# A change to a kernel

A Trainium2 kernel in raw Bass. Each change is traced through the code before it is run; then its result is given, and at the end why.

## The inputs

From the reference program:

~~~python
D_MODEL = 1024
BATCH = 1
SEQ = 512
DEPTH = 2
N_EVEN = (DEPTH + 1) // 2
N_ODD = DEPTH // 2
NSA_HEADS = 8
HEAD_DIM = 64
KV_GROUPS = 2
HEADS_PER_GROUP = NSA_HEADS // KV_GROUPS
N_BRANCH = 3
CMP_BLOCK = 32
CMP_STRIDE = 16
CMP_HIDDEN = 128
SEL_BLOCK = 64
SEL_TOPK = 8
WINDOW = 512
Q_BLOCK = 128
FORCE_BONUS = 1e4
NEG = -1e30
POOL_WIDTH = D_MODEL // 2
POOL_WINDOWS = (2, 4, 8, 16)
POOL_GROUPS = len(POOL_WINDOWS)
POOL_GROUP_DIM = POOL_WIDTH // POOL_GROUPS
NSA_WIDTH = NSA_HEADS * HEAD_DIM
KV_WIDTH = KV_GROUPS * HEAD_DIM
GATE_WIDTH = NSA_HEADS * N_BRANCH
IN_WIDTH = NSA_WIDTH + N_BRANCH * 2 * KV_WIDTH + GATE_WIDTH + POOL_WIDTH
MIX_WIDTH = NSA_WIDTH + POOL_WIDTH
CONV_WIDTH = 31
FFN_HIDDEN = -(-8 * D_MODEL // (3 * 256)) * 256
DEPTH_2 = 1
GLA_HEADS = 4
GLA_DK = 64
GLA_DV = 128
GLA_QK_DIM = GLA_HEADS * GLA_DK
GLA_V_DIM = GLA_HEADS * GLA_DV
GATE_RANK = 16
GATE_NORMALIZER = 16.0
CHUNK = 64
CONV_DIM = 512
CONV_WIDTH_2 = 3
IN_DIM = sum(IN_SPLITS)
def setup_inputs(seed=0):
    out = dict(first_inputs(seed))
    for name, value in second_inputs(seed + 1).items():
        if name != "x":
            out[name + "_2"] = value
    return out
def setup_inputs(seed=0):
    import zlib
    import numpy as np
    out = dict(_drawn_inputs(seed))
    spreads = {}
    factors = {'cmp_pos_k': 8.0,
     'conv_b_pw1': 3.768,
     'conv_ln_b': 4.489,
     'conv_b_pw2': 2.701,
     'b_gate_2': 3.8,
     'gn_g_2': 3.755,
     'ln3_g_2': 27.76}
    for name, (base, spread) in spreads.items():
        noise = np.random.default_rng([zlib.crc32(name.encode()), seed]).standard_normal(out[name].shape)
        drawn = base * np.exp(spread * noise) if base else spread * noise
        out[name] = __import__('jax').numpy.asarray(drawn.astype(out[name].dtype))
    for name, factor in factors.items():
        out[name] = (out[name] * factor).astype(out[name].dtype)
    return out
~~~

## The kernel

This version passes the check below. Parts that the changes do not touch are left out, as marked.

~~~python
from contextlib import ExitStack
import concourse.bass as bass
from concourse import mybir
F32 = mybir.dt.float32
F32R = mybir.dt.float32r
ALU = mybir.AluOpType
ACT = mybir.ActivationFunctionType
AXX = mybir.AxisListType.X
P = 128
S = 512
TB = S // P
D = 1024
KD = D // P
SLOT = 2048
NH, GR, HPG, DH = 8, 2, 4, 64
NCMP = 31
NCP = 32
FH = 2816
KF = FH // P
KHALF = KF // 2
IN1 = 1816
CONV = 31
CPAD = CONV - 1
PPAD = 16
CH = 64
NCH = S // CH
GH, GDK, GDV = 4, 64, 128
LEVELS = (32, 16, 8, 4, 2, 1)
PHASES = [
# ... lines 30 to 41 left out
NPANEL, NTILE = _n, _t
PARAMS = [("mix_norm", 16), ("ffn_norm", 16), ("final_norm", 8), ("ln1_g_2", 8), ("ln2_g_2", 8), ("ln3_g_2", 8),
          ("lnf_g_2", 8), ("pool_scale", 4), ("conv_b_pw1", 16), ("conv_b_dw", 8), ("conv_ln_g", 8),
          ("conv_ln_b", 8), ("conv_b_pw2", 8), ("b_gate_2", 2), ("gn_g_2", 1)]
COL = {}
# ... lines 47 to 54 left out
NORMS = [COL["mix_norm"], COL["ffn_norm"], COL["mix_norm"] + 8, COL["ffn_norm"] + 8, COL["final_norm"],
# ... lines 56 to 58 left out
OFF = {3: 0, 2: 512, 0: 896, 1: 1024}
class Chain:
    def __init__(self, eng, sem):
        self.eng, self.sem, self.base, self.j = eng, sem, 0, 0
    def link(self, ins):
        ins.then_inc(self.sem, 1)
        self.j += 1
        self.eng.wait_ge(self.sem, self.base + self.j)
    def loop(self, i, per):
        self.before = self.base + self.j
        self.base, self.j, self.per = i * per + self.before, 0, per
    def done(self, count):
        assert self.j == self.per, self.j
        self.base, self.j = self.before + count * self.per, 0
def program(nc, t):
    ctx = ExitStack()
    with ctx:
        def sb(name, shape, dt=F32):
            return ctx.enter_context(nc.sbuf_tensor(name, shape, dt))
        sems = {}
        def sem(name):
            if name not in sems:
                sems[name] = ctx.enter_context(nc.semaphore(name))
            return sems[name]
# ... lines 83 to 100 left out
        def region(parts):
            got = []
            with ExitStack() as r:
                for name, shape, dt in parts:
                    got.append(r.enter_context(nc.sbuf_tensor(name, shape, dt)))
            return got
# ... lines 107 to 142 left out
        ps = [ctx.enter_context(nc.psum_tensor(f"ps{i}", [P, S], F32)) for i in range(8)]
# ... lines 144 to 146 left out
        def bank(tile):
            return ps[tile % 4]
        block = ctx.enter_context(nc.Block())
        @block.sync
        def _(sp):
            def load(n, slot, halves):
                if not (isinstance(n, int) and n < 2):
                    sp.wait_ge(split_done, n - 1)
                for dst, src in halves:
                    sp.dma_start(dst, src).then_inc(raw_full[slot], 16)
            def slot8(s):
                return raw[:, s].rearrange("p (k j c) -> p k j c", k=KD, j=2)
            def cols256(w, c0, s):
                v = w.rearrange("(k p) n -> p k n", p=P)
                r = raw[:, s].rearrange("p (k c) -> p k c", k=KD)
                return [(r[:, 0:4, :], v[:, 0:4, c0]), (r[:, 4:8, :], v[:, 4:8, c0])]
            def pair(w, c0, c1, s):
                v = w.rearrange("(k p) n -> p k n", p=P)
                r = slot8(s)
                return [(r[:, :, 0, :], v[:, :, c0]), (r[:, :, 1, :], v[:, :, c1])]
            def straight(name, count, halves):
                for i in range(count):
                    n = N0[name] + i
                    load(n, n % 2, halves(i, n % 2))
            def looped(name, count, halves):
                with sp.Fori(0, count // 2) as i:
                    for j in range(2):
                        n = N0[name] + j
                        load(2 * i + n, n % 2, halves(2 * i + j, n % 2))
# ... lines 176 to 197 left out
            def ffn(up, dn, wg, wu, wd, off):
                looped(up, KF, lambda i, s: pair2(wg, bass.ds(i * 128, 128), wu, bass.ds(off + i * 128, 128), s))
                wdv = wd.rearrange("(h k p) n -> p h k n", p=P, h=2)
                r = [raw[:, s, 0:KHALF * P].rearrange("p (k c) -> p k c", k=KHALF) for s in range(2)]
                n = N0[dn]
                with sp.Fori(0, KD) as m:
                    for h in range(2):
                        s = (n + h) % 2
                        load(2 * m + n + h, s, [
                            (r[s][:, 0:6, :], wdv[:, h, 0:6, bass.ds(m * P, P)]),
                            (r[s][:, 6:KHALF, :], wdv[:, h, 6:KHALF, bass.ds(m * P, P)])])
            def pair2(wa, c0, wb, c1, s):
                r = slot8(s)
                return [(r[:, :, 0, :], wa.rearrange("(k p) n -> p k n", p=P)[:, :, c0]),
                        (r[:, :, 1, :], wb.rearrange("(k p) n -> p k n", p=P)[:, :, c1])]
            ffn("up1", "dn1", t["ffn_w_gate"][0], t["ffn_w_up"][0], t["ffn_w_down"][0], 0)
            w = t["conv_w_pw1"][0]
            looped("pw1", 8, lambda i, s: pair(w, bass.ds(i * 128, 128), bass.ds(i * 128 + D, 128), s))
            looped("pw2", 4, lambda i, s: cols256(t["conv_w_pw2"][0], bass.ds(i * 256, 256), s))
            ffn("up2", "dn2", t["ffn_w_gate"][1], t["ffn_w_up"][1], t["ffn_w_down"][1], 0)
            w2 = t["w_in_2"][0]
            straight("qk2", 2, lambda i, s: cols256(w2, bass.ds(256 * i, 256), s))
            straight("v2", 2, lambda i, s: cols256(w2, bass.ds(512 + 256 * i, 256), s))
            straight("g2", 2, lambda i, s: cols256(w2, bass.ds(1024 + 256 * i, 256), s))
            straight("glr", 1, lambda i, s: [
                (slot8(s)[:, a:a + 4, 0, 0:16], w2.rearrange("(k p) n -> p k n", p=P)[:, a:a + 4, 1536:1552])
                for a in (0, 4)])
            straight("cb2", 2, lambda i, s: cols256(w2, bass.ds(1552 + 256 * i, 256), s))
            looped("ccx", 4, lambda i, s: pair(w2, bass.ds(i * 128 + 2064, 128), bass.ds(i * 128 + 2576, 128), s))
            looped("mix2", 4, lambda i, s: cols256(t["w_out_2"][0], bass.ds(i * 256, 256), s))
            ffn("up3", "dn3", t["w_gate_upffn_2"][0], t["w_gate_upffn_2"][0], t["w_down_2"][0], FH)
            def ple(i, s):
                r = raw[:, s, 0:1280].rearrange("p (k c) -> p k c", c=P)
                return [(r[:, 0:8], t["w_ple_gate_2"][0].rearrange("(k p) n -> p k n", p=P)[:, :, bass.ds(i * P, P)]),
                        (r[:, 8:10], t["w_ple_proj_2"][0].rearrange("(k p) n -> p k n", p=P)[:, :, bass.ds(i * P, P)])]
# ... lines 233 to 238 left out
        def _(pool):
# ... lines 240 to 264 left out
            own = Chain(pool, sem("pool_seq"))
            def stage(u, r, g, first):
                if not first:
                    pool.wait_ge(sem("s_ready"), u - 1)
                    pool.wait_ge(sem("nmax_ready"), u - 1)
                h = slice(g * DH, (g + 1) * DH)
                own.link(pool.tensor_copy(slope_st[:, g:g + 1], slopes[:, bass.ds(r + g * HPG, 1)]))
                own.link(pool.tensor_copy(q_st[h, :], q_sb[h, bass.ds(r, 1), :]))
                pool.tensor_tensor(biast[:, g, :], dist[:, :], slope_st[:, g:g + 1].broadcast_to([P, S]), ALU.mult)\
                    .then_inc(sem("staged"), 1)
            def stage_rest(b):
                with pool.Fori(0, HPG - 1) as r:
                    own.loop(r, 2 * GR)
                    for g in range(GR):
                        stage(2 * r + (8 * b + g + 2), r + 1, g, False)
                    own.done(HPG - 1)
            pool.wait_ge(bank_free, T0["q"] + 8)
            for g in range(GR):
                stage(g, 0, g, True)
            for gi in range(4):
                pool.wait_ge(bank_free, T0["u"] + gi + 5)
                src, lo, w = up[:, gi], 0, 2 << gi
                for lev in range(gi + 1):
# ... lines 288 to 291 left out
                    src = dst
                pool.tensor_scalar(src[:, PPAD + w:], src[:, PPAD + w:], 1.0 / w, None, ALU.mult)
                own.link(pool.tensor_tensor(src[:, PPAD:PPAD + w], src[:, PPAD:PPAD + w], pinv[:, 0:w], ALU.mult))
                pool.tensor_tensor(up[:, gi, PPAD:], src[:, PPAD:], up[:, gi, PPAD:], ALU.subtract)\
# ... lines 296 to 298 left out
            for g in range(GR):
                stage(8 + g, 0, g, False)
            stage_rest(1)
            pool.wait_ge(bank_free, T0["qk2"] + 4)
# ... lines 303 to 312 left out
        def _(act):
            seq = Chain(act, sem("act_seq"))
            def hi(n, i=0):
                act.wait_ge(raw_full[n % 2], 32 * i + 32 * (n // 2 + 2))
                if n >= 2:
                    act.wait_ge(panel_done, 2 * i + (n - 1))
                act.activation(whi[:, n % 2], raw[:, n % 2], ACT.Copy).then_inc(hi_done, 1)
            def square(q, k, src, kk=None):
                if q or k >= 2:
                    act.wait_ge(sem("sq_added"), k + (8 * q - 1))
                act.activation(sq[:, (k if kk is None else kk) % 2], src, ACT.Square).then_inc(sem("sq_ready"), 1)
            def cast(dst, src, name, scale=1.0):
                act.activation(dst, src, ACT.Copy, scale=scale).then_inc(sem(name), 1)
            def gain(q, k):
                return par[:, bass.ds(NORMS[q] + k, 1)]
            def root(q):
                act.wait_ge(sem("sumsq"), q + 1)
                act.activation(rstd[:, :], ps[4][:, :], ACT.Sqrt, bias=(eps5 if q == LN else eps6)[:, :],
                               scale=1.0 / D).then_inc(sem("std_ready"), 1)
            hi(0)
            act.wait_ge(sem("consts_set"), 1)
            for k in range(2):
                act.wait_ge(sem("setup_copied"), k + 1)
                square(MIX, k, x[:, k])
            act.wait_ge(sem("setup_copied"), KD + 1)
            for k in range(KD):
                cast(act_hi[:, k], x[:, k], f"xhi{MIX}", gain(MIX, k))
                if k >= 2:
                    square(MIX, k, x[:, k])
            root(MIX)
            for name, count, _ in PHASES[:4]:
                for i in range(count):
                    hi(N0[name] + i + 1)
            hi(N0["gate"] + 1)
            act.wait_ge(bank_free, T0["gate"] + 5)
            act.activation(gsig, t1[0:24, 0], ACT.Sigmoid).then_inc(sem("gate_sig"), 1)
            for i in range(2):
                hi(N0["u"] + i + 1)
            for j, name in enumerate(("ck", "cv")):
                act.wait_ge(sem("cmp_set"), j + 1)
                if j:
                    act.wait_ge(panel_done, N0["cv"])
                cast(cmp_hi[:, :, :], cmpf[:, :, :], "cmp_hi")
                hi(N0[name] + 1)
                act.wait_ge(bank_free, T0[name] + 5)
                act.activation(ghid[:, j], t1[:, j, 0:62], ACT.Gelu_apprx_tanh).then_inc(sem("ghid_ready"), 1)
            act.wait_ge(sem("c_shifted"), 1)
            act.activation(s_sb[:, 0, 0:1024], s_sb[:, 0, 0:1024], ACT.Exp).then_inc(sem("c_exp"), 1)
            act.wait_ge(sem("c_pv"), 2)
            act.activation(acc[:, 1], ps[1][:, :], ACT.Copy)
            act.wait_ge(sem("c_pv"), 4)
            act.activation(acc[:, 3], ps[3][:, :], ACT.Copy).then_inc(sem("pt_a"), 1)
            def exps(u, g):
                act.wait_ge(sem("nmax_ready"), u + 1)
                for qb in range(TB):
                    w = (qb + 1) * P
                    e = s_sb[:, g, OFF[qb]:OFF[qb] + w]
                    ins = act.activation(e, e, ACT.Exp, bias=nmx[:, g, qb:qb + 1], accum_out=sm[:, g, qb:qb + 1])
                ins.then_inc(sem("p_ready"), 1)
            def copy_pt(u):
                act.wait_ge(sem("pt_ready"), 3 * u + 1)
                act.wait_ge(sem("pv_ready"), u + 1)
                act.activation(pt[:, 0:512], ps[6][:, :], ACT.Copy).then_inc(sem("pt_a"), 1)
                act.wait_ge(sem("pt_ready"), 3 * u + 3)
                act.activation(pt[:, 1024:1280], ps[6][:, 0:256], ACT.Copy).then_inc(sem("pt_a"), 1)
            for b in range(2):
                for g in range(GR):
                    exps(8 * b + g, g)
                with act.Fori(0, HPG - 1) as r:
                    for g in range(GR):
                        copy_pt(2 * r + (8 * b + g))
                        exps(2 * r + (8 * b + g + 2), g)
                for g in range(GR):
                    copy_pt(8 * b + 6 + g)
            for gi in range(4):
                act.wait_ge(sem("d_ready"), gi + 1)
                cast(act_hi[:, 4 + gi], up[:, gi, PPAD:], "d_hi")
            hi(N0["pool"] + 1)
            for k in range(4):
                act.wait_ge(sem("oT_ready"), k + 1)
                cast(act_hi[:, k], ps[4 + k][:, :], "o_hi")
            for gi in range(4):
                act.wait_ge(bank_free, T0["pool"] + gi + 5)
                cast(act_hi[:, 4 + gi], t1[:, gi % 2], "y_hi")
            def late(q, name, extra=None):
                for i in range(4):
                    hi(N0[name] + i + 1)
                    for k in (2 * i, 2 * i + 1):
                        act.wait_ge(bank_free, T0[name] + k + 5)
                        square(q, k, x[:, k])
                act.wait_ge(panel_done, N0[name] + 4)
                for k in range(KD):
                    cast(act_hi[:, k], x[:, k], f"xhi{q}", gain(q, k))
            late(FFN1, "mix")
            def ffn(f, q, up_, dn, qn):
                root(q)
                with act.Fori(0, KF // 2) as i:
                    for j in range(2):
                        hi(N0[up_] + j + 1, i)
                        act.wait_ge(bank_free, 4 * i + (T0[up_] + 2 * j + 5))
                        act.activation(t3[:, j], t1[:, j], ACT.Silu).then_inc(sem("silu_ready"), 1)
                        act.wait_ge(sem("hidden_set"), 2 * i + (KF * f + j + 1))
                        cast(hid_hi[:, bass.ds(2 * i + j, 1), :], t1[:, j], "hidden_hi")
                with act.Fori(0, 2) as i:
                    for j in range(4):
                        for h in range(2):
                            hi(N0[dn] + 2 * j + h + 1, 4 * i)
                        act.wait_ge(bank_free, 4 * i + (T0[dn] + j + 5))
                        square(qn, 4 * i + j, x[:, bass.ds(4 * i + j, 1), :], j)
                        if qn != FINAL:
                            cast(act_hi[:, bass.ds(4 * i + j, 1), :], x[:, bass.ds(4 * i + j, 1), :],
                                 f"xhi{qn}", gain(qn, 4 * i + j))
            ffn(0, FFN1, "up1", "dn1", CONVIN)
            root(CONVIN)
            with act.Fori(0, 4) as i:
                for j in range(2):
# ... lines 429 to 481 left out
            for h in range(GH):
                act.wait_ge(sem("go_sum"), h + 1)
                act.wait_ge(sem("go_rstd"), h) if h else None
                act.activation(t3[:, h % 2], ps[h][:, :], ACT.Sqrt, bias=eps6[:, :], scale=1.0 / GDV)\
                    .then_inc(sem("go_std"), 1)
# ... lines 487 to 497 left out
            def ple(i, j, more):
                if more:
                    hi(N0["ple"] + j + 1, i)
                act.wait_ge(bank_free, 4 * i + (T0["ple"] + 2 * j + 5))
                act.activation(t3[:, j], t1[:, j], ACT.Sigmoid).then_inc(sem("ple_sig"), 1)
                act.wait_ge(sem("ple_x"), 2 * i + (j + 1))
                square(OUT, 2 * i + j, x[:, bass.ds(2 * i + j, 1), :], j)
            with act.Fori(0, 3) as i:
                for j in range(2):
                    ple(i, j, True)
            ple(3, 0, True)
            ple(3, 1, False)
            root(OUT)
        @block.tensor
        def _(pe):
            def mm3(out, lhs, rhs, start, stop):
                pe.matmul(out, lhs[0], rhs[0], start=start, stop=False)
                pe.matmul(out, lhs[0], rhs[1], start=False, stop=False)
                return pe.matmul(out, lhs[1], rhs[0], start=False, stop=stop)
            def slot(n, k, width=256, c0=0):
                a = slice(k * width + c0, k * width + c0 + P)
                return whi[:, n % 2, a], wlo[:, n % 2, a]
            def act_k(k):
                return act_hi[:, k], act_lo[:, k]
            def tile(T, i4, lhs, rhs, ks, sig, start=True, stop=True, act_wait=None):
                if start:
                    pe.wait_ge(bank_free, i4 + (T + 1))
                for k in ks:
                    if act_wait:
                        pe.wait_ge(sem(act_wait), k + 1)
                    ins = mm3(bank(T)[:, :], lhs(k), rhs(k), start and k == ks[0], stop and k == ks[-1])
                ins.then_inc(sig, 1)
            def panel2(name, j, i=0, lhs=None, act_wait=None, after=None):
                n, T = N0[name] + j, T0[name] + 2 * j
                pe.wait_ge(split_done, 2 * i + (n + 1))
                for c in range(2):
                    f = lhs(n, c) if lhs else (lambda k: slot(n, k, 256, c * P))
                    tile(T + c, 4 * i, f, act_k, range(KD), panel_done if c else tile_done,
                         act_wait=act_wait if c == 0 else None)
                    if c == 0 and after:
                        after()
            def sumsq(q):
                pe.wait_ge(sem("sq_added"), 8 * q + 8)
                pe.matmul(ps[4][:, :], ones[:, :], sqacc[:, :], start=True, stop=True).then_inc(sem("sumsq"), 1)
            pe.wait_ge(sem("ident_in"), 16)
            pe.wait_ge(sem("x_in"), 16 * TB)
# ... lines 544 to 555 left out
            for i in range(2):
                panel2("q", i, act_wait=f"act{MIX}" if i == 0 else None,
                       after=(lambda: sumsq(MIX)) if i == 0 else None)
            panel2("kvc", 0)
            for br, name in enumerate(("kvs", "kvw")):
# ... lines 561 to 566 left out
            pe.wait_ge(split_done, n + 1)
            tile(T0["gate"], 0, lambda k: slot(n, k), act_k, range(KD), panel_done)
            panel2("u", 0)
            pe.wait_ge(sem("gate_sig"), 1)
            for b in range(TB):
                ins = pe.transpose(ps[7][:, b * 24:(b + 1) * 24], gsig[:, b * P:(b + 1) * P], ident[0:24, 0:24])
            ins.then_inc(sem("gT_ready"), 1)
            panel2("u", 1)
            for j, name in enumerate(("ck", "cv")):
                n, T = N0[name], T0[name]
                pe.wait_ge(split_done, n + 1)
                pe.wait_ge(sem("cmp_lo"), j + 1)
                pe.wait_ge(bank_free, T + 1)
                for k in range(16):
                    ins = mm3(bank(T)[:, 0:62], slot(n, k, P), (cmp_hi[:, k], cmp_lo[:, k]), k == 0, k == 15)
                ins.then_inc(panel_done, 1)
                pe.wait_ge(sem("ghid_ready"), j + 1)
                pe.wait_ge(sem("att_consts"), 16 * 7)
                if j == 0:
                    pe.matmul(ps[4][0:DH, 0:62], w2c[:, 0], ghid[:, 0], start=True, stop=True)\
                        .then_inc(sem("kcmp_ready"), 1)
                else:
                    for g in range(GR):
                        ins = pe.matmul(ps[5][0:NCMP, g * DH:(g + 1) * DH], ghid[:, 1, g * NCMP:(g + 1) * NCMP],
                                        w2c[:, 1], start=True, stop=True)
                    ins.then_inc(sem("vcmp_ready"), 1)
            pe.wait_ge(sem("kbd_ready"), 1)
            pe.wait_ge(sem("vbd_ready"), 1)
            pe.wait_ge(bank_free, T0["pool"] + 4)
            for b in range(TB):
                for r in range(HPG):
                    out = ps[b // 2][:, (b % 2) * 256:(b % 2 + 1) * 256].rearrange("p (g r n) -> p g r n", g=GR, r=HPG)
                    ins = pe.matmul(out[:, :, r, :], q_sb[:, r, b * P:(b + 1) * P], kbd[:, :],
                                    start=True, stop=True)
            ins.then_inc(sem("c_scores"), 1)
            pe.wait_ge(sem("c_probs"), 1)
            for g in range(GR):
                for b in range(TB):
                    ins = pe.transpose(ps[6 + g][:, b * P:(b + 1) * P],
                                       s_sb[:, 0, b * 256 + g * P:b * 256 + (g + 1) * P], ident[:, :])
            ins.then_inc(sem("c_pT"), 1)
            pe.wait_ge(sem("c_pT_copied"), 1)
            for b in range(TB):
                for g in range(GR):
                    ins = pe.matmul(ps[b][:, g * 256:(g + 1) * 256], pc_t[:, g, b * P:(b + 1) * P], vbd[:, g],
                                    start=True, stop=True)
                ins.then_inc(sem("c_pv"), 1)
            def scores(u, b, g):
                pe.wait_ge(sem("staged"), u + 1)
                h = slice(g * DH, (g + 1) * DH)
                for qb, bk, c in ((3, 0, 0), (2, 1, 0), (0, 1, 384), (1, 2, 0)):
                    ins = pe.matmul(ps[3 * g + bk][:, c:c + (qb + 1) * P], q_st[h, qb * P:(qb + 1) * P],
                                    k_sb[h, b, 0:(qb + 1) * P], start=True, stop=True)
                ins.then_inc(sem("s_ready"), 1)
            def output(u, b, g):
                def pT(kb, bk, c):
                    for qb in range(kb, TB):
                        o = OFF[qb] + kb * P
                        ins = pe.transpose(ps[bk][:, c + (qb - kb) * P:c + (qb - kb + 1) * P],
                                           s_sb[:, g, o:o + P], ident[:, :])
                    return ins
                pe.wait_ge(sem("p_ready"), u + 1)
                pe.wait_ge(sem("pt_a"), 2 * u + 1)
                pT(0, 6, 0).then_inc(sem("pt_ready"), 1)
                pe.wait_ge(sem("pv_out"), u + 1)
                pT(1, 7, 0)
                pT(3, 7, 384).then_inc(sem("pt_ready"), 1)
                pe.wait_ge(sem("pt_a"), 2 * u + 2)
                pT(2, 6, 0).then_inc(sem("pt_ready"), 1)
                pe.wait_ge(sem("pt_v"), u + 1)
                pe.wait_ge(sem("pt_a"), 2 * u + 3)
                start_of = {0: 0, 1: 512, 3: 896, 2: 1024}
                for qb in range(TB):
                    for kb in range(qb + 1):
                        o = start_of[kb] + (qb - kb) * P
                        ins = pe.matmul(ps[7][:, qb * DH:(qb + 1) * DH], pt[:, o:o + P],
                                        v_tm[:, b, kb, g * DH:(g + 1) * DH], start=kb == 0, stop=kb == qb)
                ins.then_inc(sem("pv_ready"), 1)
            pe.wait_ge(sem("c_done"), 1)
            pe.wait_ge(sem("pt_a"), 1)
            for b in range(2):
                for g in range(GR):
                    scores(8 * b + g, b, g)
                with pe.Fori(0, HPG - 1) as r:
                    for g in range(GR):
                        output(2 * r + (8 * b + g), b, g)
                        scores(2 * r + (8 * b + g + 2), b, g)
                for g in range(GR):
                    output(8 * b + 6 + g, b, g)
            n = N0["pool"]
            pe.wait_ge(split_done, n + 1)
            for gi in range(4):
                pe.wait_ge(sem("d_lo"), gi + 1)
                pe.wait_ge(bank_free, T0["pool"] + gi + 1)
                ins = mm3(bank(T0["pool"] + gi)[:, :], slot(n, gi, P), act_k(4 + gi), True, True)
            ins.then_inc(panel_done, 1)
            pe.wait_ge(sem("pv_out"), 17)
            for k in range(4):
                for b in range(TB):
                    ins = pe.transpose(ps[4 + k][:, b * P:(b + 1) * P], acc[:, b, k * P:(k + 1) * P], ident[:, :])
                ins.then_inc(sem("oT_ready"), 1)
            pe.wait_ge(sem("o_lo"), 4)
            pe.wait_ge(sem("y_lo"), 4)
            with pe.Fori(0, 2) as i:
                for j in range(2):
                    panel2("mix", j, i)
            def ffn(f, q, up_, dn):
                panel2(up_, 0, act_wait=f"act{q}", after=lambda: sumsq(q))
                panel2(up_, 1)
                with pe.Fori(1, KF // 2) as i:
                    for j in range(2):
                        panel2(up_, j, i)
                n, T = N0[dn], T0[dn]
                with pe.Fori(0, 2) as i:
                    for j in range(4):
                        for h in range(2):
                            m = n + 2 * j + h
                            pe.wait_ge(split_done, 8 * i + (m + 1))
                            pe.wait_ge(sem("hidden_lo"), KF * f + KHALF * (h + 1))
                            tile(T + j, 4 * i, lambda k: slot(m, k, P),
                                 lambda k: (hid_hi[:, h * KHALF + k], hid_lo[:, h * KHALF + k]),
                                 range(KHALF), panel_done, start=h == 0, stop=h == 1)
            ffn(0, FFN1, "up1", "dn1")
            panel2("pw1", 0, act_wait=f"act{CONVIN}", after=lambda: sumsq(CONVIN))
            panel2("pw1", 1)
            with pe.Fori(1, 4) as i:
                for j in range(2):
                    panel2("pw1", j, i)
            pe.wait_ge(sem("zsum_ready"), 1)
            pe.matmul(ps[5][:, :], ones[:, :], zsum[:, :], start=True, stop=True).then_inc(sem("zmean_ready"), 1)
            sumsq(LN)
            panel2("pw2", 0, act_wait="zlo")
# ... lines 699 to 703 left out
            sumsq(FINAL)
            panel2("qk2", 0, act_wait=f"act{GLAIN}", after=lambda: sumsq(GLAIN))
            panel2("qk2", 1)
            for name in ("v2", "g2"):
# ... lines 708 to 710 left out
            pe.wait_ge(split_done, n + 1)
            tile(T0["glr"], 0, lambda k: slot(n, k), act_k, range(KD), panel_done)
            pe.wait_ge(bank_free, T0["g2"] + 4)
            for w in range(TB):
# ... lines 715 to 721 left out
            for c in range(2):
                pe.wait_ge(sem("v2_copied"), c + 1)
                pe.matmul(ps[4 + c][:, :], wgu[:, c * P:(c + 1) * P], glr[:, :], start=True, stop=True)\
                    .then_inc(sem("logit_mm"), 1)
            with pe.Fori(0, 2) as i:
                for j in range(2):
                    panel2("ccx", j, i)
            def head(h):
                return slice((h % 2) * GDK, (h % 2 + 1) * GDK), h // 2, (h % 2) * 2 + h // 2
            pe.wait_ge(bank_free, T0["mix2"] + 4)
            for h in range(GH):
                part, c, a = head(h)
                for w in range(TB):
                    ins = pe.matmul(ps[a][:, w * P:(w + 1) * P], k2[part, c, w * P:(w + 1) * P],
                                    q2[part, c, w * P:(w + 1) * P], start=True, stop=True)
                ins.then_inc(sem("self_scores"), 1)
            for lev, m in enumerate(LEVELS):
# ... lines 739 to 743 left out
                for h in (0, 2, 1, 3):
                    part, c, a = head(h)
                    for w in range(TB):
                        o = c * S + w * P
                        right = qd[part, o:o + P].rearrange("p (b t) -> p b t", t=2 * m)[:, :, m:]
                        out = ps[4 + h % 2][:, (c * TB + w) * CH:(c * TB + w + 1) * CH]
                        ins = pe.matmul(out, kd[part, o:o + P], right, start=True, stop=True)
                    if c == 1:
                        ins.then_inc(sem("lev_scores"), 1)
# ... lines 753 to 760 left out
            for ch in range(NCH - 1):
# ... lines 762 to 764 left out
                for c in range(2):
                    ins = pe.matmul(ps[4 + ch % 4][:, c * 256:(c + 1) * 256], kdt[part, w, c, :],
                                    v2[part, w, c * 256:(c + 1) * 256], start=True, stop=True)
                ins.then_inc(sem("update_ready"), 1)
            pe.wait_ge(sem("state_set"), NCH - 1)
            for h in range(GH):
                part, c, a = head(h)
                for w in range(TB):
                    pe.matmul(ps[4 + h][:, w * P:(w + 1) * P], v2[:, w, h * GDV:(h + 1) * GDV],
                              at[:, a, w * P:(w + 1) * P], start=w == 0, stop=False, skip_group_check=True)
                for ch in range(1, NCH):
                    o = c * S + ch * CH
                    ins = pe.matmul(ps[4 + h][:, ch * CH:(ch + 1) * CH], state[part, c, ch, :], qe[part, o:o + CH],
                                    start=False, stop=ch == NCH - 1, skip_group_check=True)
                ins.then_inc(sem("go_ready"), 1)
            for h in range(GH):
                pe.wait_ge(sem("osq_ready"), h + 1)
                pe.matmul(ps[h][:, :], ones[:, :], osq, start=True, stop=True).then_inc(sem("go_sum"), 1)
            pe.wait_ge(sem("go_lo"), GH)
            pe.wait_ge(sem("yc_lo"), 4)
# ... lines 785 to 788 left out
            def ple(i, j, **kw):
                n, T = N0["ple"] + j, T0["ple"] + 2 * j
                pe.wait_ge(split_done, 2 * i + (n + 1))
                tile(T, 4 * i, lambda k: slot(n, k, P), act_k, range(KD), tile_done, act_wait=kw.get("act_wait"))
                if kw.get("act_wait"):
                    sumsq(PLE)
# ... lines 795 to 800 left out
                    pe.wait_ge(sem("pf_done"), 2)
                tile(T + 1, 4 * i, lambda k: slot(n, KD + k, P), lambda k: (pf_hi[:, k], pf_lo[:, k]), range(2),
                     panel_done)
            ple(0, 0, act_wait=f"act{PLE}")
# ... lines 805 to 820 left out
        def _(ve):
            seq = Chain(ve, sem("dve_seq"))
            def lo(n, i=0):
                ve.wait_ge(hi_done, 2 * i + (n + 1))
                ve.tensor_tensor(wlo[:, n % 2], raw[:, n % 2], whi[:, n % 2].bitcast(F32), ALU.subtract)\
                    .then_inc(split_done, 1)
            def first(name, j, i=0):
                ve.wait_ge(tile_done, 2 * i + (F0[name] + j + 1))
                return bank(T0[name] + 2 * j)
            def second(name, j, i=0):
                ve.wait_ge(panel_done, 2 * i + (N0[name] + j + 1))
                return bank(T0[name] + 2 * j + 1)
            def scaled(dst, src, parts=slice(0, P)):
                ve.tensor_tensor(dst, src[parts, :], rstd[parts, :], ALU.mult).then_inc(bank_free, 1)
            def add_square(q, k, kk=None):
                ve.wait_ge(sem("sq_ready"), k + (8 * q + 1))
                if q or k:
                    ve.wait_ge(sem("sq_added"), k + 8 * q)
                ve.tensor_tensor(sqacc[:, :], sqacc[:, :], sq[:, (k if kk is None else kk) % 2], ALU.add)\
                    .then_inc(sem("sq_added"), 1)
            def gain(q, k):
                return par[:, bass.ds(NORMS[q] + k, 1)]
            def low(dst, src, high, wait, count, sig, scale=None):
                ve.wait_ge(sem(wait), count)
                if scale is None:
                    ve.tensor_tensor(dst, src, high.bitcast(F32), ALU.subtract).then_inc(sem(sig), 1)
                else:
                    ve.scalar_tensor_tensor(out=dst, in0=src, scalar=scale, in1=high.bitcast(F32), op0=ALU.mult,
                                            op1=ALU.subtract).then_inc(sem(sig), 1)
            def low_norm(q, k):
                low(act_lo[:, k], x[:, k], act_hi[:, k], f"xhi{q}", k + 1, f"act{q}", gain(q, k))
            def inv(q):
                ve.wait_ge(sem("std_ready"), q + 1)
                ve.memset(sqacc[:, :], 0.0)
                seq.link(ve.reciprocal(rstd[:, :], rstd[:, :]))
# ... lines 856 to 871 left out
            for i in range(2):
# ... lines 873 to 875 left out
                for c in range(2):
                    src = (second if c else first)("q", i)
                    ve.scalar_tensor_tensor(out=q_sb[:, 2 * i + c], in0=src[:, :], scalar=DH ** -0.5, in1=rstd[:, :],
                                            op0=ALU.mult, op1=ALU.mult).then_inc(bank_free, 1)
            lo(N0["kvc"] + 1)
            for j in range(2):
                src = (second if j else first)("kvc", 0)
                scaled(kvc[:, j], src)
            ve.wait_ge(bank_free, T0["kvc"] + 6)
            def spread(j):
                for g in range(GR):
                    for odd in range(2):
                        ins = ve.tensor_copy(c2[odd * DH:(odd + 1) * DH, g, 0:S - odd],
                                             kvc[g * DH:(g + 1) * DH, j, odd:S])
                seq.link(ins)
            def blocks(j):
                pos = par[:, COL["cmp_pos_v" if j else "cmp_pos_k"]:][:, 0:16]
                for g in range(GR):
                    for h in range(2):
                        src = c2[:, g, 16 * h:16 * h + 16 * NCMP].rearrange("p (n l b) -> p l n b", l=8, b=2)[:, :, :, 0]
                        ins = ve.tensor_tensor(cmpf[:, 8 * h:8 * h + 8, g * NCMP:(g + 1) * NCMP], src,
                                               pos[:, 8 * h:8 * h + 8].unsqueeze(2).broadcast_to([P, 8, NCMP]),
                                               ALU.add)
                ins.then_inc(sem("cmp_set"), 1)
            spread(0)
            blocks(0)
            for br, name in enumerate(("kvs", "kvw")):
                lo(N0[name] + 1)
                scaled(k_sb[:, br], first(name, 0))
                src = second(name, 0)
                scaled(vf[:, br], src)
# ... lines 907 to 914 left out
            for c in range(2):
                scaled(up[:, c, PPAD:], (second if c else first)("u", 0))
            ve.wait_ge(sem("gT_ready"), 1)
            seq.link(ve.tensor_copy(g_tm[:, :, :].rearrange("p b c -> p (b c)"), ps[7][:, 0:TB * 24]))
            lo(N0["u"] + 2)
            for c in range(2):
                scaled(up[:, 2 + c, PPAD:], (second if c else first)("u", 1))
            low(cmp_lo[:, :, :], cmpf[:, :, :], cmp_hi[:, :, :], "cmp_hi", 1, "cmp_lo")
            spread(1)
# ... lines 924 to 949 left out
            def over(v):
                return v.unsqueeze(2).broadcast_to([P, 32, NCP])
            seq.link(ve.tensor_reduce(cmx[:, :], c3, AXX, ALU.max))
            ve.tensor_tensor(c3, c3, over(cmx[:, :]), ALU.subtract).then_inc(sem("c_shifted"), 1)
            ve.wait_ge(sem("c_exp"), 1)
            seq.link(ve.tensor_reduce(csm[:, :], c3, AXX, ALU.add))
            seq.link(ve.reciprocal(csm[:, :], csm[:, :]))
            for b in range(TB):
                ins = ve.tensor_tensor(csm[:, 8 * b:8 * b + 8], csm[:, 8 * b:8 * b + 8],
                                       g_tm[:, b, :].rearrange("p (h n) -> p h n", n=3)[:, :, 0], ALU.mult)
            seq.link(ins)
            seq.link(ve.tensor_tensor(c3, c3, over(csm[:, :]), ALU.mult))
            for b in range(TB):
                pb = s_sb[:, 0, b * 256:(b + 1) * 256].rearrange("p (h n) -> p h n", n=NCP)
                ins = ve.tensor_tensor(pb, pb, cvalid[:, b, :].unsqueeze(1).broadcast_to([P, 8, NCP]), ALU.mult)
            ins.then_inc(sem("c_probs"), 1)
            ve.wait_ge(sem("c_pT"), 1)
            for g in range(GR):
                ins = ve.tensor_copy(pc_t[:, g], ps[6 + g][:, :])
            ins.then_inc(sem("c_pT_copied"), 1)
            for b in (0, 2):
                ve.wait_ge(sem("c_pv"), b + 1)
                ins = ve.tensor_copy(acc[:, b], ps[b][:, :])
            ins.then_inc(sem("c_done"), 1)
            ve.wait_ge(sem("c_done"), 1)
            ve.wait_ge(sem("pt_a"), 1)
            def softmax(u, g):
                ve.wait_ge(sem("s_ready"), u + 1)
                ve.wait_ge(sem("staged"), u + 1)
                ve.memset(nmx[:, g, :], 0.0)
                for qb, bk, c in ((3, 0, 0), (2, 1, 0), (0, 1, 384), (1, 2, 0)):
                    w = (qb + 1) * P
                    ins = ve.tensor_tensor_reduce(s_sb[:, g, OFF[qb]:OFF[qb] + w], ps[3 * g + bk][:, c:c + w],
                                                  biast[:, g, S - w:S], 1.0, -3e38, ALU.add, ALU.max,
                                                  mx[:, g, qb:qb + 1])
                seq.link(ins)
                ve.tensor_scalar(nmx[:, g, :], mx[:, g, :], -1.0, None, ALU.mult).then_inc(sem("nmax_ready"), 1)
            def output(u, r, b, g):
                ve.wait_ge(sem("p_ready"), u + 1)
                seq.link(ve.reciprocal(rec[:, :], sm[:, g, :]))
                seq.link(ve.tensor_tensor(rg[:, :].unsqueeze(2), rec[:, :].unsqueeze(2),
                                          g_tm[:, :, bass.ds(3 * r + (12 * g + 1 + b), 1)], ALU.mult))
                ve.wait_ge(sem("pt_ready"), 3 * u + 2)
                ve.tensor_copy(pt[:, 512:1024], ps[7][:, :]).then_inc(sem("pt_v"), 1)
                ve.wait_ge(sem("pv_ready"), u + 2)
                seq.link(ve.tensor_tensor(otmp[:, :, :], ps[7][:, 0:TB * DH].rearrange("p (b d) -> p b d", b=TB),
                                          rg[:, :].unsqueeze(2).broadcast_to([P, TB, DH]), ALU.mult))
                o = acc[:, :, bass.ds(DH * r + g * HPG * DH, DH)]
                ve.tensor_tensor(o, o, otmp[:, :, :], ALU.add).then_inc(sem("pv_out"), 1)
                ve.wait_ge(sem("pv_out"), u + 2)
            for b in range(2):
                for g in range(GR):
                    softmax(8 * b + g, g)
                with ve.Fori(0, HPG - 1) as r:
                    seq.loop(r, 8)
                    for g in range(GR):
                        output(2 * r + (8 * b + g), r, b, g)
                        softmax(2 * r + (8 * b + g + 2), g)
                    seq.done(HPG - 1)
                for g in range(GR):
                    output(8 * b + 6 + g, HPG - 1, b, g)
            for gi in range(4):
                low(act_lo[:, 4 + gi], up[:, gi, PPAD:], act_hi[:, 4 + gi], "d_hi", gi + 1, "d_lo")
            lo(N0["pool"] + 1)
            for k in range(4):
                low(act_lo[:, k], ps[4 + k][:, :], act_hi[:, k], "o_hi", k + 1, "o_lo")
            ve.wait_ge(panel_done, N0["pool"] + 1)
            for gi in range(4):
                if gi >= 2:
                    ve.wait_ge(sem("y_hi"), gi - 1)
                ve.tensor_scalar(t1[:, gi % 2], bank(T0["pool"] + gi)[:, :],
                                 par[:, COL["pool_scale"] + gi:COL["pool_scale"] + gi + 1], None, ALU.mult)\
                    .then_inc(bank_free, 1)
                low(act_lo[:, 4 + gi], t1[:, gi % 2], act_hi[:, 4 + gi], "y_hi", gi + 1, "y_lo")
            def late(q, name, bias=None):
                for i in range(4):
                    lo(N0[name] + i + 1)
                    for c in range(2):
                        k = 2 * i + c
                        src = (second if c else first)(name, i)
                        if bias is None:
                            ve.tensor_tensor(x[:, k], x[:, k], src[:, :], ALU.add).then_inc(bank_free, 1)
                        else:
                            ve.scalar_tensor_tensor(out=x[:, k], in0=src[:, :], scalar=par[:, bias + k:bias + k + 1],
                                                    in1=x[:, k], op0=ALU.add, op1=ALU.add).then_inc(bank_free, 1)
# ... lines 1035 to 1038 left out
            def ffn(f, q, up_, dn, qn):
                inv(q)
                with ve.Fori(0, KF // 2) as i:
                    for j in range(2):
                        lo(N0[up_] + j + 1, i)
                        scaled(t1[:, j], first(up_, j, i))
                        scaled(t2[:, j], second(up_, j, i))
                        ve.wait_ge(sem("silu_ready"), 2 * i + (KF * f + j + 1))
# ... lines 1047 to 1070 left out
            with ve.Fori(0, 4) as i:
                seq.loop(i, 2 * CONV)
                for j in range(2):
                    m = 2 * i + j
                    lo(N0["pw1"] + j + 1, i)
                    seq.link(ve.tensor_copy(wtap[:, j].unsqueeze(2), taps_of[:, :, bass.ds(m, 1)]))
                    scaled(t1[:, j], first("pw1", j, i))
                    scaled(t2[:, j], second("pw1", j, i))
                    ve.wait_ge(sem("glu_sig"), 2 * i + (j + 1))
# ... lines 1080 to 1102 left out
            ve.wait_ge(sem("zmean_ready"), 1)
            seq.link(ve.tensor_scalar(mean[:, :], ps[5][:, :], 1.0 / D, None, ALU.mult))
            for k in range(KD):
                ve.tensor_tensor(zc[:, k], zc[:, k], mean[:, :], ALU.subtract).then_inc(sem("ln_centered"), 1)
# ... lines 1107 to 1129 left out
            for i, dst in enumerate((q2, k2)):
# ... lines 1131 to 1133 left out
                for c in range(2):
                    src = (second if c else first)("qk2", i)
                    ve.scalar_tensor_tensor(out=dst[:, c], in0=src[:, :], scalar=1.0 if i else GDK ** -0.5,
                                            in1=rstd[:, :], op0=ALU.mult, op1=ALU.mult).then_inc(bank_free, 1)
            for name, dst in (("v2", v2f), ("g2", gs)):
                for i in range(2):
                    lo(N0[name] + i + 1)
                    for c in range(2):
                        scaled(dst[:, 2 * i + c], (second if c else first)(name, i))
            lo(N0["glr"] + 1)
            ve.wait_ge(panel_done, N0["glr"] + 1)
# ... lines 1145 to 1148 left out
            for i in range(2):
                lo(N0["cb2"] + i + 1)
                for c in range(2):
                    scaled(cbt[:, 2 * i + c], (second if c else first)("cb2", i))
            for c in range(2):
                ve.wait_ge(sem("logit_mm"), c + 1)
                ve.tensor_scalar(la[:, c * S:(c + 1) * S], ps[4 + c][:, :],
                                 par[:, COL["b_gate_2"] + c:COL["b_gate_2"] + c + 1], None, ALU.add)\
                    .then_inc(sem("logit_ready"), 1)
            ve.wait_ge(sem("gla_set"), 3)
            for i in range(4):
                lo(N0["ccx"] + i + 1)
                scaled(t1[:, i % 2], first("ccx", i))
                scaled(t2[:, i % 2], second("ccx", i))
                ve.wait_ge(bank_free, T0["ccx"] + 2 * i + 6)
# ... lines 1164 to 1250 left out
            def ple(i, j, more):
                if more:
                    lo(N0["ple"] + j + 1, i)
                scaled(t1[:, j], first("ple", j, i))
                src = second("ple", j, i)
                ve.wait_ge(sem("ple_sig"), 2 * i + (j + 1))
                ve.tensor_tensor(t2[:, j], src[:, :], t3[:, j], ALU.mult).then_inc(bank_free, 1)
                ve.wait_ge(bank_free, 4 * i + (T0["ple"] + 2 * j + 6))
                xk = x[:, bass.ds(2 * i + j, 1), :]
                ve.tensor_tensor(xk, xk, t2[:, j], ALU.add).then_inc(sem("ple_x"), 1)
                add_square(OUT, 2 * i + j, j)
# ... lines 1262 to 1274 left out
_CONSTS = ["ident", "dist", "slopes", "cbias", "cvalid", "pinv", "glm"]
_INS = ["x", "mix_norm", "ffn_norm", "nsa_w_in", "cmp_pos_k", "cmp_pos_v", "cmp_k_w1", "cmp_k_w2", "cmp_v_w1",
# ... lines 1277 to 1305 left out
def kernel(**inputs):
# ... lines 1307 to 1312 left out
    for name in _INS + _CONSTS:
        a = _np.ascontiguousarray(consts[name] if name in consts else inputs[name])
        arrays[f"in_{name}_dram"] = a
        tensors[name] = nc.dram_tensor(f"in_{name}_dram", a.shape, mybir.dt.from_np(a.dtype), kind="ExternalInput").ap()
    tensors["out"] = nc.dram_tensor("out_0_dram", (1, S, D), F32, kind="ExternalOutput").ap()
# ... lines 1318 to 1321 left out
~~~

## The check

Each version is built for the chip and then run in the instruction-level simulator with its race detector on. The run must end, and the outputs must be finite and agree with the reference within bounds. A version can fail by a data race, a semaphore race, a deadlock, NaN or inf, wrong values, a read of memory that it has not written, or a refusal by the build. The simulator fills memory that was never written with NaN and refuses most reads of bytes that still belong to an earlier tile.

## Change 1, to the kernel above

~~~diff
--- before.py
+++ after.py
@@ -369,21 +369,21 @@
                     e = s_sb[:, g, OFF[qb]:OFF[qb] + w]
                     ins = act.activation(e, e, ACT.Exp, bias=nmx[:, g, qb:qb + 1], accum_out=sm[:, g, qb:qb + 1])
                 ins.then_inc(sem("p_ready"), 1)
-            def copy_pt(u):
+            def copy_pt(u, g):
                 act.wait_ge(sem("pt_ready"), 3 * u + 1)
                 act.wait_ge(sem("pv_ready"), u + 1)
                 act.activation(pt[:, 0:512], ps[6][:, :], ACT.Copy).then_inc(sem("pt_a"), 1)
-                act.wait_ge(sem("pt_ready"), 3 * u + 3)
-                act.activation(pt[:, 1024:1280], ps[6][:, 0:256], ACT.Copy).then_inc(sem("pt_a"), 1)
+                act.wait_ge(sem("pt_ready"), 3 * u + 2)
+                act.activation(pt[:, 1024:1280], ps[3 * g + 2][:, 256:512], ACT.Copy).then_inc(sem("pt_a"), 1)
             for b in range(2):
                 for g in range(GR):
                     exps(8 * b + g, g)
                 with act.Fori(0, HPG - 1) as r:
                     for g in range(GR):
-                        copy_pt(2 * r + (8 * b + g))
+                        copy_pt(2 * r + (8 * b + g), g)
                         exps(2 * r + (8 * b + g + 2), g)
                 for g in range(GR):
-                    copy_pt(8 * b + 6 + g)
+                    copy_pt(8 * b + 6 + g, g)
             for gi in range(4):
                 act.wait_ge(sem("d_ready"), gi + 1)
                 cast(act_hi[:, 4 + gi], up[:, gi, PPAD:], "d_hi")
@@ -618,7 +618,7 @@
                     ins = pe.matmul(ps[3 * g + bk][:, c:c + (qb + 1) * P], q_st[h, qb * P:(qb + 1) * P],
                                     k_sb[h, b, 0:(qb + 1) * P], start=True, stop=True)
                 ins.then_inc(sem("s_ready"), 1)
-            def output(u, b, g):
+            def output(u, b, g, then=None):
                 def pT(kb, bk, c):
                     for qb in range(kb, TB):
                         o = OFF[qb] + kb * P
@@ -628,11 +628,12 @@
                 pe.wait_ge(sem("p_ready"), u + 1)
                 pe.wait_ge(sem("pt_a"), 2 * u + 1)
                 pT(0, 6, 0).then_inc(sem("pt_ready"), 1)
+                pT(2, 3 * g + 2, 256).then_inc(sem("pt_ready"), 1)
                 pe.wait_ge(sem("pv_out"), u + 1)
                 pT(1, 7, 0)
                 pT(3, 7, 384).then_inc(sem("pt_ready"), 1)
-                pe.wait_ge(sem("pt_a"), 2 * u + 2)
-                pT(2, 6, 0).then_inc(sem("pt_ready"), 1)
+                if then:
+                    then()
                 pe.wait_ge(sem("pt_v"), u + 1)
                 pe.wait_ge(sem("pt_a"), 2 * u + 3)
                 start_of = {0: 0, 1: 512, 3: 896, 2: 1024}
@@ -649,8 +650,7 @@
                     scores(8 * b + g, b, g)
                 with pe.Fori(0, HPG - 1) as r:
                     for g in range(GR):
-                        output(2 * r + (8 * b + g), b, g)
-                        scores(2 * r + (8 * b + g + 2), b, g)
+                        output(2 * r + (8 * b + g), b, g, lambda: scores(2 * r + (8 * b + g + 2), b, g))
                 for g in range(GR):
                     output(8 * b + 6 + g, b, g)
             n = N0["pool"]
@@ -989,7 +989,7 @@
                 seq.link(ve.reciprocal(rec[:, :], sm[:, g, :]))
                 seq.link(ve.tensor_tensor(rg[:, :].unsqueeze(2), rec[:, :].unsqueeze(2),
                                           g_tm[:, :, bass.ds(3 * r + (12 * g + 1 + b), 1)], ALU.mult))
-                ve.wait_ge(sem("pt_ready"), 3 * u + 2)
+                ve.wait_ge(sem("pt_ready"), 3 * u + 3)
                 ve.tensor_copy(pt[:, 512:1024], ps[7][:, :]).then_inc(sem("pt_v"), 1)
                 ve.wait_ge(sem("pv_ready"), u + 2)
                 seq.link(ve.tensor_tensor(otmp[:, :, :], ps[7][:, 0:TB * DH].rearrange("p (b d) -> p b d", b=TB),
~~~

### Trace

1. Hunks in order.
   - ACT `copy_pt(u, g)`: the second copy now waits `pt_ready >= 3u+2` and reads `ps[3 * g + 2][:, 256:512]` instead of `ps[6][:, 0:256]`. The call sites pass `g`.
   - PE `output(..., then=None)`: `pT(2, 3 * g + 2, 256)` moves to second place, ahead of the `pv_out` wait. The wait `pt_a >= 2u+2` is removed, and `then()` is called before the `pt_v` wait.
   - PE loop: `scores(u+2, b, g)` becomes that `then`, so it is issued before the PV matmuls of u.
   - DVE `output`: the wait before the `ps[7]` copy rises from `3u+2` to `3u+3`.

2. Columns of bank `3g+2`. `scores` lists `(3,0,0), (2,1,0), (0,1,384), (1,2,0)`. The last entry writes `ps[3g+2][:, 0:256]`, so 256:512 is unused by scores. `pT(2, 3g+2, 256)` runs qb = 2 and 3, writing columns 256:384 and 384:512. The bytes are disjoint and end at the bank's 512 fp32. ACT copies 256 columns into `pt[:, 1024:1280]`, matching `start_of[2] = 1024` for two 128-wide blocks. The geometry is right, as are the operands: ACT may read PSUM and PE may write it.

3. Counts of `pt_ready`. PE increments three times per unit: kb 0, kb 2, then kb 1 and 3. For u=0 ACT waits 1 then 2, and DVE waits 3. For u=5 they are 16, 17 and 18; for u=15 they are 46, 47 and 48. PE is the sole writer, and its matmuls complete in program order. DVE reads `ps[7]` only after `pT(3, 7, 384)`. ACT still adds two to `pt_a` per unit over the initial one, so `2u+3` means both copies are finished. The renumbering agrees.

4. Does removing `pt_a >= 2u+2` expose `ps[6]`? That wait protected `pT(2, 6, 0)` from the copy of kb 0, and kb 2 no longer lands there. The next `pT(0, 6, 0)`, for u+1, waits `pt_a >= 2u+3`, after both copies of u. Bank 6 is closed by that line.

5. Is the bank `3g+2` write of `pT(2, ...)` safe when it starts? Its last earlier reader in DVE is `softmax(u, g)`. PE waits `p_ready >= u+1`; `exps(u)` waits `nmax_ready >= u+1`, and that increment follows `seq.link(ins)` on the reductions. The previous ACT copy from this bank belongs to u-2 and is covered by `pt_a >= 2u+1`. This access is ordered on both sides.

6. Can the early scores deadlock? `scores(u+2)` waits `staged >= u+3`. `stage(u+2)` waits `s_ready >= u+1` and `nmax_ready >= u+1`, which concern units up to u and precede `p_ready >= u+1`. At u=0 that is scores 0 and softmax 0; at u=5 it is unit 5; the last looped trip, u=13, needs unit 13. None depends on the PV of u. The lambda is called inside the same trip, so `r` and `g` are current. No cycle arises here.

7. Do the early scores overwrite operands in use? They read `q_st[h]`, staged for u+2, and Pool's `stage(u+4)` waits `s_ready >= u+3`. Banks `3g` and `3g+1` were last read by `softmax(u)`, finished before `p_ready`. DVE's `softmax(u+2)` rewrites `s_sb[:, g]` only after `output(u)`, which waits `pv_ready >= u+2`, so all transposes of u have read it. These three buffers hold.

8. What orders `scores(u+2)` against the new ACT copy of u? Both touch bank `3g+2`: PE writes columns 0:256 and ACT reads 256:512, on all 128 partitions. Formerly scores came after the PV matmuls of u, whose `pt_a >= 2u+3` placed them behind both copies. Now `then()` stands before that wait.
   - The waits PE has passed by then are `p_ready >= u+1`, `pt_a >= 2u+1`, `pv_out >= u+1` and `staged >= u+3`.
   - For u=0, g=0 these are 1, 1, 1 and 3. `p_ready` 1 is raised by `exps(0)`, before `copy_pt(0)`. `pt_a` 1 predates the loop. `pv_out` 1 predates the output of unit 0. `staged` 3 needs only `s_ready` 1 and `nmax_ready` 1.
   - None follows ACT's read of `ps[2][:, 256:512]`, which needs `pt_a` 3 to be known complete.

9. Could ACT happen always to be finished? On the first trip ACT runs `exps(0)`, then `exps(1)`, and only then `copy_pt(0)`. PE may issue its transposes as soon as `exps(0)` finishes, then the four score matmuls, of which the last, `(1, 2, 0)`, writes `ps[2]`. ACT may reach the copy before, during or after it; no semaphore decides. A middle trip, u=5, g=1, has the same gap on bank 5: `pt_a >= 11` is passed, while the copy's completion is `pt_a` 13. At u=13 the passed count is 27 against a needed 29. The tail units 14 and 15 have no `then`, so they are free of it.

10. Do disjoint columns excuse it? The Trainium skill's page on PSUM says that PE writing and ACT reading one bank in the same 32-partition quadrant at once is a hardware error even at disjoint columns, and that colliding reads mostly return wrong data; it asks for guarding by bank and quadrant. Both accesses span all four quadrants, so the columns give no protection. `start=True` clears bits and not data, so the kb 2 bytes themselves survive; the fault is the concurrent bank access.

11. Remaining places. DVE's read of new scores in bank `3g+2` follows `pv_ready >= u+2`, hence after the ACT copy, so DVE and ACT do not meet there. ACT writes `pt[:, 1024:1280]` after `pv_ready >= u+1`, so the previous PV has read it. After the loops, PE has passed the final `pt_a` wait before the pool tiles reuse banks 0 to 3. The initial increments of `pv_ready` and `pv_out` are in lines left out, and the diff does not alter them.

12. Weighing. Counts, bytes, operands and progress all hold. The one fault is the missing order between `scores(u+2)` and the copy from `ps[3 * g + 2]`, present from the first trip as an unordered pair on every schedule. A bank-level race check should stop there first; the remaining doubt is whether that check judges by bank or by bytes and actual overlap, since no byte is shared. The forecast is a data race in the form of a PSUM bank conflict.

Verdict before the run: it fails with a data race (chance of passing: 21 in 100).

### Result

The version failed with a data race.

~~~text
PsumBankConflict: PSUM bank conflict (core 0): Activation READ(ps2) and the earlier PE WRITE(ps2) both use PSUM bank 2, partitions 0-31, and nothing orders them: the earlier instruction is PE instruction #562 and engine Activation is only synchronized with PE instructions through #554.
Prior Instruction I-2759 :  PE Matmult out=[dt.float32@ps2_set:[[512, 128], [1, 256]]] in=[dt.float32@k_sb_set:[[1024, 64], [1, 256]], dt.float32@q_st_set+128:[[512, 64], [1, 128]]] start_tensor_calc=True stop_tensor_calc=True tile_size=(64, 128) tile_position=(0, 0)  update:S[s_ready]++1
Current Instruction I-897 : ACT Activation wait:S[pt_ready]>=R[Activation_tmp_894] out=[dt.float32@pt_set+1024:[[1280, 128], [1, 256]]] in=[dt.float32@ps2_set+256:[[512, 128], [1, 256]], 0, 1, 0] func=ActivationFunctionType.Copy  update:S[pt_a]++1
~~~

## Trying a fix

Step 8 already found it. The PE write of `ps2`, #562, is the `(1, 2, 0)` matmul of `scores(2)`; I-897 is ACT's second copy of unit 0, reading columns 256:512. ACT is synchronized only through #554, and `then()` precedes PE's wait on `pt_a`.

~~~diff
--- before.py
+++ after.py
@@ -633,8 +633,8 @@
                 pT(1, 7, 0)
                 pT(3, 7, 384).then_inc(sem("pt_ready"), 1)
+                pe.wait_ge(sem("pt_a"), 2 * u + 3)
                 if then:
                     then()
                 pe.wait_ge(sem("pt_v"), u + 1)
-                pe.wait_ge(sem("pt_a"), 2 * u + 3)
                 start_of = {0: 0, 1: 512, 3: 896, 2: 1024}
                 for qb in range(TB):
~~~

`pt_a >= 2u+3` counts both copies of unit u, so `scores(u+2)` writes bank `3g+2` only after ACT has read it, while still preceding the PV matmuls. ACT's copies need `pt_ready` up to `3u+2` and `pv_ready >= u+1`, all issued before the new wait, so no cycle forms. No count changes, and the PV matmuls keep both waits. What remains is a second conflict hidden behind the first; the other banks trace clean. Chance of passing: 92 in 100.

The patched version passed the check.

The run confirms that `pt_a >= 2u+3` before `then()` orders the reported pair; the patched version was not run on a chip. The patch cures the fault, though it also holds back the matmuls on banks `3g` and `3g+1`, giving up their possible overlap with ACT's copies; the scores still precede the PV matmuls. That `pv_ready >= u+1` is issued in time at u=0 rests on left-out lines. Only the `(1, 2, 0)` score matmul shares a bank with the copy, so the same wait placed just before that matmul would order the reported pair and leave the other three free.

## Why change 1 failed

The rule is the check's: two engines on one PSUM bank and partitions need an order between them. The Trainium skill's page on PSUM agrees, even for disjoint columns. In the passing kernel `scores` followed the whole of `output`, hence its wait `pt_a >= 2u+3`, and the copy read `ps[6]`. On hardware the collision arises only if the two accesses overlap in time; that was not run.

The trace in hindsight. The forecast was right. Step 8 decided it, and step 10 supplied the bank and quadrant rule. The recounts in step 9, 11 against 13 for u=5 and 27 against 29 for u=13, hold. Step 11 leaves the initial `pv_ready` and `pv_out` increments to left-out lines, and says so. The result settles the doubt in step 12: the check judges by bank, since the reported operands share no byte. The patched version passed with the order that step 8 found missing.

To carry over. When a PE write is moved ahead of a wait, or a PSUM read is moved into the unused columns of another tile's bank, look for a semaphore that orders each cross-engine pair on that bank and quadrant, whether or not the columns overlap.
